# A change to a kernel

A Trainium2 kernel in raw Bass. Each change is traced through the code before it is run; then its result is given, and at the end why.

## The inputs

From the reference program:

~~~python
D_MODEL = 1024
BATCH = 1
SEQ = 128
DEPTH = 2
DEC_BATCH = 1
DEC_SEQ = 512
PAST_LEN = 256
GRID_W = 64
N_EVEN = (DEPTH + 1) // 2
N_ODD = DEPTH // 2
N_MOD = 9
D_FF = 2816
EPS = 1e-6
ROPE_BASE = 10000.0
NEG = -1e30
MLA_HEADS = 8
MLA_NOPE = 64
MLA_ROPE = 32
MLA_QK = MLA_NOPE + MLA_ROPE
MLA_V = 64
MLA_Q_LORA = 256
MLA_KV_LORA = 128
M_HEADS = 4
M_DK = 64
M_DV = 128
M_CHUNK = 128
S_HEADS = 16
S_KV_HEADS = 4
S_GROUP = S_HEADS // S_KV_HEADS
S_HEAD_DIM = 64
S_WINDOW = 128
S_BLOCK = 128
DENSE_Q_BLOCK = 128
DENSE_SWEEP_KEYS = 2048
EVEN_SPLITS = (MLA_Q_LORA, MLA_KV_LORA, MLA_ROPE, M_HEADS * M_DK, M_HEADS * M_DK, M_HEADS * M_DV, M_HEADS * M_DV, 4 * M_HEADS)
EVEN_SPLIT_IDX = tuple(int(v) for v in np.cumsum(EVEN_SPLITS)[:-1])
EVEN_IN = sum(EVEN_SPLITS)
EVEN_MIX = MLA_HEADS * MLA_V + M_HEADS * M_DV
ODD_IN = (S_HEADS + 2 * S_KV_HEADS) * S_HEAD_DIM
ODD_MIX = S_HEADS * S_HEAD_DIM
kernel_name = 'hybrid_mla_mlstm_swa_flow_step'
~~~

The reference program's inputs, by name, type and shape:

~~~text
x_prompt: float32 [1, 128, 1024]
x_sample: float32 [1, 512, 1024]
cache_mla_ckv: float32 [1, 1, 256, 128]
cache_mla_krope: float32 [1, 1, 256, 32]
state_mlstm_C: float32 [1, 1, 2, 4, 64, 128]
state_mlstm_n: float32 [1, 1, 2, 4, 64]
state_mlstm_m: float32 [1, 1, 2, 4]
cache_swa_k: float32 [1, 1, 4, 256, 64]
cache_swa_v: float32 [1, 1, 4, 256, 64]
c: float32 [1, 1024]
c_ctx: float32 [1024]
ada_w: float32 [2, 1024, 9216]
ada_b: float32 [2, 9216]
norm_g: float32 [2, 6, 1024]
ffn_w_gate: float32 [2, 2, 1024, 2816]
ffn_w_up: float32 [2, 2, 1024, 2816]
ffn_w_down: float32 [2, 2, 2816, 1024]
even_w_in: float32 [1, 1024, 1968]
mla_g_qa: float32 [1, 256]
mla_g_kva: float32 [1, 128]
mla_w_qb: float32 [1, 256, 768]
mla_w_kvb: float32 [1, 128, 1024]
mlstm_gate_b: float32 [1, 16]
mlstm_g_out: float32 [1, 512]
even_w_out: float32 [1, 1024, 1024]
odd_w_in: float32 [1, 1024, 1536]
swa_sink: float32 [1, 16]
odd_w_out: float32 [1, 1024, 1024]
~~~

## The kernel

This version passes the check below. Parts that the changes do not touch are left out, as marked.

~~~python
from contextlib import ExitStack
import concourse.bass as bass
from concourse import mybir
F32 = mybir.dt.float32
F32R = mybir.dt.float32r
BF16 = mybir.dt.bfloat16
ACT = mybir.ActivationFunctionType
ALU = mybir.AluOpType
AX = mybir.AxisListType
P = 128
D = 1024
KT = D // P
CTX, LAT = 128, 512
T = CTX + LAT
TH = T // 2
PAST = 256
FF = 2816
FT = FF // P
NMOD = 9
EPS = 1e-6
SLOT = 11 * P
MLA_HEADS, NOPE, ROPE, MLA_V, Q_LORA = 8, 64, 32, 64, 256
MLA_QK = NOPE + ROPE
M_HEADS, M_DK, M_DV = 4, 64, 128
CHUNKS = T // P
S_HEADS, KV_HEADS, HEAD = 16, 4, 64
KEYS = CTX + PAST + LAT
# ... lines 28 to 37 stand in the diff
        if f == 3:
            order += [("odd_in", 6, 8), ("odd_out", 4, 8)]
        order += [(f"gu{f}", FT, 8), (f"dn{f}", 8, 11)]
    for i, (name, blocks, tiles) in enumerate(order):
# ... lines 42 to 64 left out
def build(nc, io, upto=99):
    S = plan_stages()
    N_CHUNKS = max(s["base"] + 2 * s["blocks"] for s in S.values())
    with ExitStack() as ctx:
        def sb(name, shape, dt=F32):
            return ctx.enter_context(nc.sbuf_tensor(name, shape, dt))
        def sem(name):
            return ctx.enter_context(nc.semaphore(name))
        xT = sb("xT", [P, KT, T])
        w_raw = sb("w_raw", [P, 2, SLOT])
        w_hi = sb("w_hi", [P, 2, SLOT], F32R)
        w_lo = sb("w_lo", [P, 2, SLOT], F32R)
# ... lines 77 to 88 left out
        causal = sb("causal", [P, 2, P])
# ... lines 90 to 94 left out
        ps = ctx.enter_context(nc.psum_tensor("ps", [P, 8, 512], F32))
        with ExitStack() as scope:
            def asb(name, shape, dt=F32):
                return scope.enter_context(nc.sbuf_tensor(name, shape, dt))
            cond = asb("cond", [P, KT, 2])
            cond_silu = asb("cond_silu", [P, KT, 2])
            cond_hl = asb("cond_hl", [P, KT, P], F32R)
            mod_rows = asb("mod_rows", [P, 2, 512])
# ... lines 103 to 108 stand in the diff
            hx_hi = fsb("hx_hi", [P, KT, T], F32R)
            hx_lo = fsb("hx_lo", [P, KT, T], F32R)
            tmp = fsb("tmp", [P, 2, T])
# ... lines 112 to 119 left out
        with ExitStack() as scope:
            def esb(name, shape, dt=F32, s=scope):
                return s.enter_context(nc.sbuf_tensor(name, shape, dt))
# ... lines 123 to 129 left out
            with ExitStack() as even:
                pm = esb("pm", [P, 13, T], s=even)
# ... lines 132 to 140 left out
                with ExitStack() as ml:
                    vaug = esb("vaug", [P, CHUNKS, M_HEADS, 2 * P], s=ml)
                    ktok = esb("ktok", [P, CHUNKS, M_HEADS * M_DK], s=ml)
# ... lines 144 to 162 stand in the diff
                v_old = esb("v_old", [P, PAST // P, KV_HEADS // 2, 3, HEAD], s=odd)
                k_old = esb("k_old", [P, 2, PAST], s=odd)
                rope_o = esb("rope_o", [P, 2, LAT], s=odd)
# ... lines 166 to 171 left out
        with ExitStack() as scope:
            for name, shape in (("y_", [P, KT, T]), ("sq_", [P, 2, T]), ("ssq_", [P, T])):
                scope.enter_context(nc.sbuf_tensor(name, shape, F32))
# ... lines 175 to 177 left out
            w_kvb = scope.enter_context(nc.sbuf_tensor("w_kvb", [P, 2, MLA_HEADS * 64], F32))
            ckv_keys = scope.enter_context(nc.sbuf_tensor("ckv_keys", [P, KEYS], F32))
        with ExitStack() as scope:
# ... lines 181 to 194 stand in the diff
        msq_ready, rstd_ready = sem("msq_ready"), sem("rstd_ready")
        x_ready, xsq_ready, xsq_used = sem("x_ready"), sem("xsq_ready"), sem("xsq_used")
        pre_ready, hxhi_ready, hx_ready = sem("pre_ready"), sem("hxhi_ready"), sem("hx_ready")
        out_stored = sem("out_stored")
        proj_done = sem("proj_done")
        mix_loaded, mix_loaded2, mix_loaded3 = sem("mix_loaded"), sem("mix_loaded2"), sem("mix_loaded3")
        lora_sq, lora_sum, lora_rstd, lora_ready = sem("lora_sq"), sem("lora_sum"), sem("lora_rstd"), sem("lora_ready")
        built, built_act, built_dve = sem("built"), sem("built_act"), sem("built_dve")
        s_ready, max_done, diag_ready, st_ready = sem("s_ready"), sem("max_done"), sem("diag_ready"), sem("st_ready")
        sink_arg, sink_exp, sink_ready, attn_const = sem("sink_arg"), sem("sink_exp"), sem("sink_ready"), sem("attn_const")
        p_ready, pv_done, o_ready, o_scaled = sem("p_ready"), sem("pv_done"), sem("o_ready"), sem("o_scaled")
# ... lines 206 to 211 stand in the diff
        hm_sq, hm_sum, hm_rstd, hm_f, hm_hi, mix_ready = (sem("hm_sq"), sem("hm_sum"), sem("hm_rstd"), sem("hm_f"),
                                                         sem("hm_hi"), sem("mix_ready"))
        odd_swap, odd_rope = sem("odd_swap"), sem("odd_rope")
        chained = {}
        CONSTS = 9 * 16
# ... lines 217 to 219 left out
        def link(eng, chain, ins):
            chained[chain.name] = chained.get(chain.name, 0) + 1
            ins.then_inc(chain, 1)
            eng.wait_ge(chain, chained[chain.name])
        ada_w, ffn_gu, ffn_dn = io["ada_w"], io["ffn_gu"], io["ffn_dn"]
# ... lines 225 to 228 left out
        def split_hi(act, c, slot, tiles, wait_used=True):
            act.wait_ge(raw_ready[slot], (c // 2) * 16 + 16 if isinstance(c, int) else c * 8 + (16 - 8 * slot))
            if wait_used:
                act.wait_ge(w_used, c - 1)
            nc.scalar.copy(w_hi[:, slot, 0:tiles * P], w_raw[:, slot, 0:tiles * P]).then_inc(hi_done, 1)
        def split_lo(dve, c, slot, tiles, wait_used=True):
            dve.wait_ge(hi_done, c + 1)
            if wait_used:
                dve.wait_ge(w_used, c - 1)
            nc.vector.tensor_tensor(w_lo[:, slot, 0:tiles * P], w_raw[:, slot, 0:tiles * P],
                                    w_hi[:, slot, 0:tiles * P], ALU.subtract).then_inc(lo_done, 1)
        def mod_col(layer, idx, k, cond_i):
            j = (layer * NMOD + idx) * KT + k
            return mods[:, j, cond_i:cond_i + 1]
        SUBS = []
        for layer in range(2):
# ... lines 245 to 251 stand in the diff
            s["blocks_out"] = KT if s["kind"] == "ffn" else KT // 2
            chunk0 += 2 * (s["tiles_in"] + s["blocks_out"])
            gu0 += FT if s["kind"] == "ffn" else 0
# ... lines 255 to 260 left out
        def evacuated(i):
            a = sum(kind in BY_ACT for kind, _ in BUILD[:i])
            return a, i - a
# ... lines 264 to 271 stand in the diff
            def key_block(g, j):
                if layer == 0:
                    c = 0 if g["n"] < 0 else CTX + j * P
                    return kh[0:MLA_QK, g["h"], c:c + P]
                rs, p, local = slice(g["r"], g["r"] + 64), g["h"] // 2, g["local"][1] - g["local"][0]
# ... lines 277 to 282 left out
            def unit_scores(g, i):
# ... lines 284 to 286 left out
                bank = 2 * (u % 2)
# ... lines 288 to 479 left out
        def pe_mixer(pe, s):
# ... lines 481 to 542 left out
            for c in range(CHUNKS):
                if c >= 4:
                    pe.wait_ge(turn_act, 2 * (c - 3))
                pair = 2 * (c % 4)
# ... lines 547 to 551 left out
            pe.wait_ge(turn_act, 2 * CHUNKS)
            pe.wait_ge(rows_ready, 1)
            for c in range(CHUNKS):
                ins = nc.tensor.transpose(ps[:, 0, c * ROWS:(c + 1) * ROWS], rows[0:ROWS, 1, c * P:(c + 1) * P],
                                          ident[0:ROWS, 0:ROWS])
# ... lines 557 to 597 stand in the diff
        def act_mixer(act, s):
            if s["layer"] == 1:
                for c in range(CHUNKS):
# ... lines 601 to 615 left out
            for i, (kind, h) in enumerate(BUILD):
# ... lines 617 to 619 left out
                pair = i % 4
# ... lines 621 to 635 left out
            nc.scalar.activation(rows[0:ROWS, 5, :], rows[0:ROWS, 5, :], ACT.Ln, bias=one_col[0:ROWS, 0:1]).then_inc(gate_act, 1)
            for c in range(CHUNKS):
                act.wait_ge(turn_ready, c + 1)
                pair = 2 * (c % 4)
                nc.scalar.copy(ktok[:, c, :], ps[:, pair, 0:2 * P]).then_inc(turn_act, 1)
# ... lines 641 to 660 stand in the diff
            for h in range(M_HEADS):
                act.wait_ge(hm_f, h + 1)
                nc.scalar.copy(hx_hi[:, 4 + h, :], hm[:, h, :]).then_inc(hm_hi, 1)
        def dve_mixer(dve, s):
# ... lines 665 to 724 left out
            def seen(row, d, c):
                if d == 0:
                    return rows[0:M_HEADS, row, c * P:(c + 1) * P], rows[0:M_HEADS, row, (c + 1) * P - 1:(c + 1) * P]
                part = rows[32:32 + M_HEADS, row, c * P:(c + 1) * P]
# ... lines 729 to 753 left out
            for c in range(CHUNKS):
                nc.vector.tensor_scalar(rows3[R, 1, c * P:(c + 1) * P], rows[R, M, c * P:(c + 1) * P], -1.0,
                                        m_in[R, c:c + 1], ALU.mult, ALU.add)
            nc.vector.scalar_tensor_tensor(out=rows3[R, 2, :], in0=rows[R, B, :], scalar=-1.0, in1=rows[R, M, :],
# ... lines 758 to 816 stand in the diff
                nc.vector.tensor_tensor(hx_lo[:, 4 + h, :], hm[:, h, :], hx_hi[:, 4 + h, :].bitcast(F32),
                                        ALU.subtract).then_inc(mix_ready, 1)
        def sp_mixer_loads(sp, s):
            sp.wait_ge(w_used, s["chunk"])
            if s["layer"] == 0:
                sp.dma_start(w_qb[:], io["w_qb"]).then_inc(mix_loaded, 16)
                for h in range(MLA_HEADS):
                    sp.dma_start(kh[NOPE:MLA_QK, h, CTX:CTX + PAST], io["krope_old"]).then_inc(mix_loaded, 16)
# ... lines 825 to 829 left out
        def sp_mixer_loads2(sp, s):
            sp.wait_ge(w_used, s["chunk"] + 2 * s["tiles_in"])
            if s["layer"] == 0:
                for dst, name in ((rope_e, "rope_e"), (swap_e, "swap_e"), (pick_rows, "pick_rows"), (w_kvb, "w_kvb")):
                    sp.dma_start(dst[:], io[name]).then_inc(mix_loaded2, 16)
                sp.dma_start(ckv_keys[:, CTX:CTX + PAST], io["ckv_old"]).then_inc(mix_loaded2, 16)
                sp.wait_ge(lora_ready, 3)
                sp.dma_start(io["out_ckv"], ckv_keys[:, 0:CTX]).then_inc(out_stored, 16)
                sp.dma_start(io["out_krope"], pm[NOPE:MLA_QK, PM_GATES, 0:CTX]).then_inc(out_stored, 16)
# ... lines 839 to 845 stand in the diff
                sp.wait_ge(proj_done, 16 + 12)
                sp.dma_start(io["out_kv"], po[:, 8:12, 0:CTX]).then_inc(out_stored, 16)
        @block.sync
        def _(sp):
            for dst, name in ((cond, "cond"), (norm_g, "norm_g"), (ada_bias, "ada_b"), (pick, "pick"),
                              (neg_sink[:, 0:S_HEADS], "sinks"), (gains, "gains"), (row_bias, "row_bias"), (ident, "ident"),
                              (causal, "causal")):
                sp.dma_start(dst if name == "sinks" else dst[:], io[name]).then_inc(in_loaded, 16)
            def load(c, slot, src, tiles, wait=True):
# ... lines 855 to 873 stand in the diff
                    with sp.Fori(0, KT) as b:
                        for q in range(2):
                            load(2 * b + (chunk + q), q, ffn_dn[f, b, q], 11)
# ... lines 877 to 896 left out
        def _(act):
            act.wait_ge(in_loaded, CONSTS)
            act.wait_ge(const_ready, 1)
            nc.scalar.copy(ones_r[:], ones[:]).then_inc(attn_const, 1)
            nc.scalar.copy(ident_b[:], ident[:]).then_inc(attn_const, 1)
            for i in range(4):
                nc.scalar.copy(causal_b[:, :, i, :], causal[:]).then_inc(attn_const, 1)
            nc.scalar.activation(cond_silu[:], cond[:], ACT.Silu).then_inc(cond_act, 1)
# ... lines 905 to 925 stand in the diff
                def rms(count, sums, value):
                    act.wait_ge(sums, value)
                    link(act, act_chain, nc.scalar.activation(halves(rstd[:]), bank_pair(0), ACT.Ln,
                                                              bias=eps_col[:, 0:1], scale=1.0 / D))
                    nc.scalar.activation(rstd[:], rstd[:], ACT.Exp, scale=-0.5).then_inc(rstd_ready, 1)
# ... lines 931 to 937 stand in the diff
                            act.wait_ge(xsq_used, KT * n + k - 1)
                        nc.scalar.activation(tmp[:, k % 2, :], xT[:, k, :], ACT.Square).then_inc(xsq_ready, 1)
                squares(n)
                rms(2 * n, xsq_used, KT * (n + 1))
                for k in range(KT):
                    act.wait_ge(pre_ready, KT * n + k + 1)
                    for ci, (a, b) in enumerate(GROUPS):
                        last = nc.scalar.activation(hx_hi[:, k, a:b], tmp[:, k % 2, a:b], ACT.Identity,
# ... lines 946 to 1012 left out
        def _(dve):
# ... lines 1014 to 1016 left out
            nc.vector.memset(sink_half[:], 0.0).then_inc(dve_chain, 1)
            chained[dve_chain.name] = 1
            dve.wait_ge(dve_chain, 1)
            nc.vector.memset(sink_half[:, 1, :], 1.0)
            nc.vector.memset(one_col[:], 1.0).then_inc(const_ready, 1)
# ... lines 1022 to 1045 stand in the diff
                    for ci in range(2):
                        j = (layer * NMOD + 3 * sub + 1) * KT
                        last = nc.vector.scalar_tensor_tensor(out=mods[:, j:j + KT, ci], in0=mods[:, j:j + KT, ci],
# ... lines 1049 to 1051 left out
                        last = nc.vector.scalar_tensor_tensor(out=mods[:, j:j + KT, ci], in0=mods[:, j:j + KT, ci],
                                                              scalar=1.0 if sub == 1 else 0.5,
                                                              in1=norm_g[:, layer, 2 * sub + 1, :],
# ... lines 1055 to 1061 stand in the diff
                def scaled(k):
                    if k >= 2:
                        dve.wait_ge(hx_ready, KT * n + k - 1)
                    for ci, (a, b) in enumerate(GROUPS):
                        last = nc.vector.scalar_tensor_tensor(out=tmp[:, k % 2, a:b], in0=xT[:, k, a:b],
# ... lines 1067 to 1069 left out
                def low(k):
                    dve.wait_ge(hxhi_ready, KT * n + k + 1)
                    for ci, (a, b) in enumerate(GROUPS):
                        last = nc.vector.scalar_tensor_tensor(out=hx_lo[:, k, a:b], in0=tmp[:, k % 2, a:b],
# ... lines 1074 to 1136 left out
                def gated(k):
                    for ci, (a, b) in enumerate(GROUPS):
                        last = nc.vector.scalar_tensor_tensor(out=yb[:, k, a:b], in0=yb[:, k, a:b],
# ... lines 1140 to 1142 left out
                def added(k):
                    dve.wait_ge(y_scaled, KT * n + k + 1)
                    nc.vector.tensor_tensor(xT[:, k, :], xT[:, k, :], yb[:, k, :], ALU.add).then_inc(x_ready, 1)
# ... lines 1146 to 1148 left out
                    added(k - 1)
                added(KT - 1)
        @block.tensor
# ... lines 1152 to 1180 stand in the diff
                        pe.wait_ge(hx_ready, wait_k + t + 1)
                    wh = w_hi[:, q, t * P:(t + 1) * P]
                    wl = w_lo[:, q, t * P:(t + 1) * P]
                    k = k0 + t
                    for w, a in ((wh, hi), (wh, lo), (wl, hi)):
                        for h in range(2):
                            last = nc.tensor.matmul(ps[:, out_bank + h, 0:TH], w, a[:, k, h * TH:(h + 1) * TH],
# ... lines 1188 to 1194 stand in the diff
                for k in range(KT):
                    pe.wait_ge(xsq_ready, KT * n + k + 1)
                    for h in range(2):
                        last = nc.tensor.matmul(ps[:, h, 0:TH], ones[:], tmp[:, k % 2, h * TH:(h + 1) * TH],
                                                start=(k == 0), stop=(k == KT - 1))
                    last.then_inc(xsq_used, 1)
# ... lines 1201 to 1250 left out
                for h in range(2):
                    last = nc.tensor.matmul(ps[:, h, 0:TH], ones[:], sums[:, h * TH:(h + 1) * TH],
# ... lines 1253 to 1255 left out
def lay_out(inp):
# ... lines 1257 to 1263 left out
    b = f["ada_b"].reshape(2 * NMOD * KT, P).T
    out["ada_b"] = c(np.stack([b, b], -1))
    pick = np.zeros((P, 2), np.float32)
# ... lines 1267 to 1274 stand in the diff
    w = f["ffn_w_down"].reshape(4, 2, 11, P, KT, P).transpose(0, 4, 1, 3, 2, 5)
    out["ffn_dn"] = c(w).reshape(4, KT, 2, P, SLOT)
    def tiles(w):
# ... lines 1278 to 1331 left out
    st = np.zeros((2, M_HEADS, M_DK, 2 * P), np.float32)
# ... lines 1333 to 1344 left out
    order = [4 * (2 * p + half) + m for p in range(2) for m in range(4) for half in range(2)]
# ... lines 1346 to 1361 left out
    st = r["out_state"].reshape(2, M_DK, 2, 2, 2 * P).transpose(2, 3, 0, 1, 4).reshape(1, 1, 2, M_HEADS, M_DK, 2 * P)
# ... lines 1363 to 1371 left out
    io = {k[3:]: nc.dram_tensor(k, v.shape, mybir.dt.from_np(v.dtype), kind="ExternalInput").ap()
          for k, v in arrays.items()}
    for name, shape in OUTS.items():
        io[name] = nc.dram_tensor("res_" + name, shape, F32, kind="ExternalOutput").ap()
# ... lines 1376 to 1378 left out
~~~

## The check

Each version is built for the chip and then run in the instruction-level simulator with its race detector on. The run must end, and the outputs must be finite and agree with the reference within bounds. A version can fail by a data race, a semaphore race, a deadlock, NaN or inf, wrong values, a read of memory that it has not written, or a refusal by the build. The simulator fills memory that was never written with NaN and refuses most reads of bytes that still belong to an earlier tile.

## Change 1, to the kernel above

~~~diff
--- before.py
+++ after.py
@@ -28,10 +28,12 @@
 NEG = -1e30
 ROWS = 36
 PM_GATES, PM_Q, PM_K, PM_V, PM_O = 0, 1, 3, 5, 9
+ADA_GROUPS = 2 * NMOD * D // 512
+ADA_SLOTS = 4
 GROUPS = ((0, CTX), (CTX, T))
 def plan_stages():
     stages, first = {}, 0
-    order = [("ada", 2 * 18 * 2, 8)]
+    order = []
     for f in range(4):
         if f == 1:
             order += [("even_in", 8, 8), ("even_out", 4, 8)]
@@ -103,6 +105,9 @@
             pick = asb("pick", [P, 2])
             ada_bias = asb("ada_bias", [P, 2 * NMOD * KT, 2])
             norm_g = asb("norm_g", [P, 2, 6, KT])
+            ada_raw = asb("ada_raw", [P, ADA_SLOTS, KT, 512])
+            ada_hi = asb("ada_hi", [P, 2, KT, 512], F32R)
+            ada_lo = asb("ada_lo", [P, 2, KT, 512], F32R)
         with ExitStack() as scope:
             def fsb(name, shape, dt=F32):
                 return scope.enter_context(nc.sbuf_tensor(name, shape, dt))
@@ -144,19 +149,16 @@
                     onehot = esb("onehot", [P, 8, P], s=ml)
                     rows3 = esb("rows3", [P, 3, T], s=ml)
                     acol = esb("acol", [P, CHUNKS, ROWS], s=ml)
-                    decay = esb("decay", [P, T], s=ml)
-                    weigh = esb("weigh", [P, T], s=ml)
-                    g_inter = esb("g_inter", [P, T], s=ml)
-                    floor_m = esb("floor_m", [P, T], s=ml)
-                    q_inter = esb("q_inter", [P, 2, T], s=ml)
-                    k_w = esb("k_w", [P, CHUNKS, M_DK], s=ml)
+                    decay = esb("decay", [P, LAT], s=ml)
+                    q_inter = esb("q_inter", [P, 2, 2, LAT], s=ml)
+                    k_w = esb("k_w", [P, 4, M_DK], s=ml)
                     state = esb("state", [P, 5, 2 * P], s=ml)
                     state0 = esb("state0", [P, 2, 2, 2 * P], s=ml)
                     state_out = esb("state_out", [P, 2, 2, 2 * P], s=ml)
                     with ExitStack() as early:
                         rows = esb("rows", [P, 6, T], s=early)
                     hm = esb("hm", [P, M_HEADS, T], s=ml)
-                    hs = esb("hs", [P, T], s=ml)
+                    hs = esb("hs", [P, LAT], s=ml)
             with ExitStack() as odd:
                 po = esb("po", [P, 12, T], s=odd)
                 v_new = esb("v_new", [P, CHUNKS, KV_HEADS // 2, 3, HEAD], s=odd)
@@ -181,14 +183,22 @@
             scope.enter_context(nc.sbuf_tensor("hx_hi_mla", [P, KT // 2, T], F32))
             with ExitStack() as part:
                 out_e = part.enter_context(nc.sbuf_tensor("out_e", [P, 2, 2, 512], F32))
+            with ExitStack() as part:
+                weigh = part.enter_context(nc.sbuf_tensor("weigh", [P, 2, LAT], F32))
             scope.enter_context(nc.sbuf_tensor("hx_rest", [P, KT, T], F32))
-            diag_e = scope.enter_context(nc.sbuf_tensor("diag_e", [P, 4, 4, P], F32R))
-        in_loaded = sem("in_loaded")
+            with ExitStack() as part:
+                diag_e = part.enter_context(nc.sbuf_tensor("diag_e", [P, 4, 4, P], F32R))
+            with ExitStack() as part:
+                g_inter = part.enter_context(nc.sbuf_tensor("g_inter", [P, 2, LAT], F32))
+                floor_m = part.enter_context(nc.sbuf_tensor("floor_m", [P, 2, LAT], F32))
+        in_loaded, x_loaded = sem("in_loaded"), sem("x_loaded")
         const_ready = sem("const_ready")
         raw_ready = [sem("raw_ready0"), sem("raw_ready1")]
         hi_done, lo_done, w_used = sem("hi_done"), sem("lo_done"), sem("w_used")
         act_chain, dve_chain, y_scaled = sem("act_chain"), sem("dve_chain"), sem("y_scaled")
         cond_act, cond_ready = sem("cond_act"), sem("cond_ready")
+        ada_loaded = [sem(f"ada_loaded{q}") for q in range(ADA_SLOTS)]
+        ada_hi_done, ada_lo_done, ada_used = sem("ada_hi_done"), sem("ada_lo_done"), sem("ada_used")
         row_ready, col_ready, mod_added, mods_ready = sem("row_ready"), sem("col_ready"), sem("mod_added"), sem("mods_ready")
         silu_done, mul_done, hhi_done, block_free = sem("silu_done"), sem("mul_done"), sem("hhi_done"), sem("block_free")
         sq_ready, ssq_done = sem("sq_ready"), sem("ssq_done")
@@ -206,6 +216,7 @@
         ohi_done, o_done = sem("ohi_done"), sem("o_done")
         gate_act, gate_rows, rows_ready = sem("gate_act"), sem("gate_rows"), sem("rows_ready")
         turn_ready, turn_act, turn_dve = sem("turn_ready"), sem("turn_act"), sem("turn_dve")
+        m_ready = sem("m_ready")
         kq_ready, decay_arg, decay_ready = sem("kq_ready"), sem("decay_arg"), sem("decay_ready")
         weigh_ready, gain_ready, state_ready = sem("weigh_ready"), sem("gain_ready"), sem("state_ready")
         numden_ready, head_done = sem("numden_ready"), sem("head_done")
@@ -245,7 +256,7 @@
             SUBS += [dict(kind="ffn", f=2 * layer, layer=layer, idx=0), dict(kind="mix", layer=layer, idx=3),
                      dict(kind="ffn", f=2 * layer + 1, layer=layer, idx=6)]
         SUBS = SUBS[:upto]
-        chunk0, gu0 = S["ada"]["blocks"] * 2, 0
+        chunk0, gu0 = 0, 0
         for s in SUBS:
             s.update(chunk=chunk0, gu0=gu0)
             s["tiles_in"] = {"ffn": FT, "mix": 8 if s["layer"] == 0 else 6}[s["kind"]]
@@ -264,8 +275,23 @@
         QPOS = {h: BUILD.index(("q", h)) for h in range(MLA_HEADS)}
         def pair_flat(i):
             return ps[:, 2 * i:2 * i + 2, :].rearrange("p b c -> p (b c)")
-        def seq_dir(i):
-            return i // 2, i % 2
+        ML_UNITS = [(None, parity) for parity in range(2)] + [(h, d) for h in range(M_HEADS) for d in range(2)]
+        def ml_blocks(unit):
+            if unit[0] is None:
+                return [(h, d, 0) for d in range(2) for h in (unit[1], unit[1] + 2)]
+            return [(unit[0], unit[1], c) for c in range(1, CHUNKS)]
+        def ml_rows(unit):
+            r = 64 * ((unit[1] if unit[0] is None else unit[0]) % 2)
+            return slice(r, r + 64)
+        def ml_order(d):
+            return (1, 2, 3, 4) if d == 0 else (4, 3, 2, 1)
+        M_BANK, G_BANK, FLOOR_BANK, KQ_BANK, NUM_BANK = 0, 1, 2, 3, 4
+        def gain_cols(j):
+            return ps[:, G_BANK + j // 2, (j % 2) * 2 * P:(j % 2 + 1) * 2 * P]
+        def scratch(h):
+            if h < 3:
+                return q_inter[:].rearrange("p a b t -> p (a b t)")[:, h * T:(h + 1) * T]
+            return g_inter[:].rearrange("p a t -> p (a t)")[:, 0:T]
         def pe_attention(pe, layer):
             steps = attention_plan(layer)
             prob, diag = (prob_e, prob_o)[layer], (diag_e, diag_o)[layer]
@@ -557,41 +583,60 @@
             ins.then_inc(turn_ready, 1)
             pe.wait_ge(turn_act, 2 * CHUNKS + 1)
             pe.wait_ge(mix_loaded3, 32)
-            for i in range(2 * M_HEADS):
-                h, d = seq_dir(i)
-                r = 64 * (h % 2)
-                if i >= 1:
-                    pe.wait_ge(head_done, i)
-                for j, pair in ((0, 0), (1, 2), (2, 3)):
-                    flat = pair_flat(pair)
-                    for a, b in ((0, 512), (512, T)):
-                        ins = nc.tensor.matmul(flat[:, a:b], onehot[0:ROWS, 4 * d + h, :], rows3[0:ROWS, j, a:b],
-                                               start=True, stop=True)
-                flat = pair_flat(1)
-                for c in range(CHUNKS):
-                    ins = nc.tensor.matmul(flat[:, c * P:(c + 1) * P], pm[r:r + 64, PM_K + h // 2, c * P:(c + 1) * P],
-                                           pm[r:r + 64, PM_Q + h // 2, c * P:(c + 1) * P], start=True, stop=True)
-                ins.then_inc(kq_ready, 1)
-                pe.wait_ge(weigh_ready, i + 1)
-                for j, c in enumerate((0, 1, 2, 3) if d == 0 else (0, 4, 3, 2)):
-                    ins = nc.tensor.matmul(pair_flat(2)[r:r + 64, j * 2 * P:(j + 1) * 2 * P], k_w[:, c, :],
-                                           vaug[:, c, h, :], start=True, stop=True)
+            def first(u):
+                (head, d), rs = ML_UNITS[u], ml_rows(ML_UNITS[u])
+                def spread(row, bank):
+                    if head is None:
+                        for b, (h, d_b, _) in enumerate(ml_blocks(ML_UNITS[u])):
+                            ins = nc.tensor.matmul(ps[:, bank, b * P:(b + 1) * P], onehot[0:ROWS, 4 * d_b + h, :],
+                                                   rows3[0:ROWS, row, 0:CTX], start=True, stop=True)
+                        return ins
+                    return nc.tensor.matmul(ps[:, bank, :], onehot[0:ROWS, 4 * d + head, :], rows3[0:ROWS, row, CTX:T],
+                                            start=True, stop=True)
+                if u:
+                    pe.wait_ge(decay_arg, u)
+                spread(0, M_BANK).then_inc(m_ready, 1)
+                if u:
+                    pe.wait_ge(weigh_ready, u)
+                for b, (h, _, c) in enumerate(ml_blocks(ML_UNITS[u])):
+                    nc.tensor.matmul(ps[:, KQ_BANK, b * P:(b + 1) * P], pm[rs, PM_K + h // 2, c * P:(c + 1) * P],
+                                     pm[rs, PM_Q + h // 2, c * P:(c + 1) * P], start=True, stop=True)
+                if u:
+                    pe.wait_ge(state_ready, u)
+                spread(1, G_BANK)
+                spread(2, FLOOR_BANK).then_inc(kq_ready, 1)
+            first(0)
+            for u, (head, d) in enumerate(ML_UNITS):
+                rs = ml_rows(ML_UNITS[u])
+                pe.wait_ge(weigh_ready, u + 1)
+                if head is None:
+                    gains_of = [(h, 0, b, b) for b, (h, _, _) in enumerate(ml_blocks(ML_UNITS[u]))]
+                else:
+                    gains_of = [(head, c, c - 1, j) for j, c in enumerate(ml_order(d)[0:3])]
+                for h, c, b, j in gains_of:
+                    ins = nc.tensor.matmul(gain_cols(j)[rs], k_w[:, b, :], vaug[:, c, h, :], start=True, stop=True)
                 ins.then_inc(gain_ready, 1)
-                pe.wait_ge(state_ready, i + 1)
-                for c in range(CHUNKS):
-                    cols = slice(c * P, (c + 1) * P)
-                    for pair, vs, st in ((0, vaug[:, c, h, 0:P], state[:, c, 0:P]), (1, vaug[:, c, h, P:], state[:, c, P:])):
-                        nc.tensor.matmul(pair_flat(pair)[:, cols], vs, weigh[:, cols], start=True, stop=(c == 0))
+                if u + 1 < len(ML_UNITS):
+                    first(u + 1)
+                pe.wait_ge(state_ready, u + 1)
+                if u >= 2:
+                    pe.wait_ge(head_done, u - 1)
+                for b, (h, _, c) in enumerate(ml_blocks(ML_UNITS[u])):
+                    cols = slice(b * P, (b + 1) * P)
+                    for which in range(2):
+                        part = slice(which * P, (which + 1) * P)
+                        out = ps[:, NUM_BANK + 2 * (u % 2) + which, cols]
+                        ins = nc.tensor.matmul(out, vaug[:, c, h, part], weigh[:, u % 2, cols], start=True, stop=(c == 0))
                         if c > 0:
-                            ins = nc.tensor.matmul(pair_flat(pair)[:, cols], st, q_inter[:, h % 2, cols], start=False,
+                            ins = nc.tensor.matmul(out, state[:, c, part], q_inter[:, h % 2, d, cols], start=False,
                                                    stop=True)
                 ins.then_inc(numden_ready, 1)
-            pe.wait_ge(head_done, 2 * M_HEADS)
+            pe.wait_ge(head_done, len(ML_UNITS))
             for h in range(M_HEADS):
                 pe.wait_ge(hm_sq, h + 1)
                 for n in range(2):
                     ins = nc.tensor.matmul(ps[:, 2 * h + n, 0:TH], ones[:],
-                                           (decay, weigh, g_inter, floor_m)[h][:, n * TH:(n + 1) * TH],
+                                           scratch(h)[:, n * TH:(n + 1) * TH],
                                            start=True, stop=True)
                 ins.then_inc(hm_sum, 1)
             pe.wait_ge(mix_ready, M_HEADS)
@@ -641,20 +686,20 @@
                 nc.scalar.copy(vaug[:, c, :, 0:P], ps[:, pair + 1, :].rearrange("p (h v) -> p h v", v=P)).then_inc(turn_act, 1)
             act.wait_ge(turn_ready, CHUNKS + 1)
             nc.scalar.copy(acol[:].rearrange("p c r -> p (c r)"), ps[:, 0, 0:CHUNKS * ROWS]).then_inc(turn_act, 1)
-            for i in range(2 * M_HEADS):
-                act.wait_ge(kq_ready, i + 1)
-                if i >= 1:
-                    act.wait_ge(head_done, i)
-                nc.scalar.activation(g_inter[:], pair_flat(2)[:, 0:T], ACT.Exp)
-                nc.scalar.activation(floor_m[:], pair_flat(3)[:, 0:T], ACT.Exp).then_inc(gate_act, 1)
-                act.wait_ge(decay_arg, i + 1)
+            for u in range(len(ML_UNITS)):
+                act.wait_ge(decay_arg, u + 1)
                 nc.scalar.activation(decay[:], decay[:], ACT.Exp).then_inc(decay_ready, 1)
-            act.wait_ge(head_done, 2 * M_HEADS)
+                act.wait_ge(kq_ready, u + 1)
+                if u >= 2:
+                    act.wait_ge(head_done, u - 1)
+                nc.scalar.activation(g_inter[:, u % 2, :], ps[:, G_BANK, :], ACT.Exp)
+                nc.scalar.activation(floor_m[:, u % 2, :], ps[:, FLOOR_BANK, :], ACT.Exp).then_inc(gate_act, 1)
+            act.wait_ge(head_done, len(ML_UNITS))
             for h in range(M_HEADS):
-                nc.scalar.activation((decay, weigh, g_inter, floor_m)[h][:], hm[:, h, :], ACT.Square).then_inc(hm_sq, 1)
+                nc.scalar.activation(scratch(h), hm[:, h, :], ACT.Square).then_inc(hm_sq, 1)
             for h in range(M_HEADS):
                 act.wait_ge(hm_sum, h + 1)
-                out = (decay, weigh, g_inter, floor_m)[h][:]
+                out = scratch(h)
                 link(act, act_chain, nc.scalar.activation(halves(out), bank_pair(h), ACT.Ln, bias=eps_col[:, 0:1],
                                                           scale=1.0 / M_DV))
                 nc.scalar.activation(out, out, ACT.Exp, scale=-0.5).then_inc(hm_rstd, 1)
@@ -758,59 +803,81 @@
                                            op0=ALU.mult, op1=ALU.subtract).then_inc(rows_ready, 1)
             dve.wait_ge(turn_act, 2 * CHUNKS + 1)
             dve.wait_ge(mix_loaded3, 32)
-            for i in range(2 * M_HEADS):
-                h, d = seq_dir(i)
-                r = 64 * (h % 2)
-                rs = slice(r, r + 64)
-                row = 32 * d + h
-                dve.wait_ge(kq_ready, i + 1)
-                for c in range(CHUNKS):
-                    cols = slice(c * P, (c + 1) * P)
-                    ins = nc.vector.scalar_tensor_tensor(out=decay[:, cols], in0=pair_flat(0)[:, cols],
-                                                         scalar=acol[:, c, row:row + 1], in1=causal[:, d, :],
+            def weights(u):
+                (head, d), rs, blocks = ML_UNITS[u], ml_rows(ML_UNITS[u]), ml_blocks(ML_UNITS[u])
+                dve.wait_ge(m_ready, u + 1)
+                for b, (h, d_b, c) in enumerate(blocks):
+                    cols, row = slice(b * P, (b + 1) * P), 32 * d_b + h
+                    ins = nc.vector.scalar_tensor_tensor(out=decay[:, cols], in0=ps[:, M_BANK, cols],
+                                                         scalar=acol[:, c, row:row + 1], in1=causal[:, d_b, :],
                                                          op0=ALU.add, op1=ALU.add)
                 ins.then_inc(decay_arg, 1)
-                dve.wait_ge(gate_act, 1 + i + 1)
-                nc.vector.tensor_tensor(q_inter[rs, h % 2, :], pm[rs, PM_Q + h // 2, :], g_inter[rs, :], ALU.mult)
-                dve.wait_ge(decay_ready, i + 1)
-                nc.vector.scalar_tensor_tensor(out=weigh[:], in0=pair_flat(1)[:, 0:T], scalar=M_DK ** -0.5,
+                dve.wait_ge(gate_act, 1 + u + 1)
+                if head is not None:
+                    nc.vector.tensor_tensor(q_inter[rs, head % 2, d, :], pm[rs, PM_Q + head // 2, CTX:T],
+                                            g_inter[rs, u % 2, :], ALU.mult)
+                dve.wait_ge(decay_ready, u + 1)
+                nc.vector.scalar_tensor_tensor(out=weigh[:, u % 2, :], in0=ps[:, KQ_BANK, :], scalar=M_DK ** -0.5,
                                                in1=decay[:], op0=ALU.mult, op1=ALU.mult)
-                for c in range(CHUNKS):
-                    last = (c + 1) * P - 1 if d == 0 else c * P
-                    ins = nc.vector.tensor_scalar(k_w[:, c, :], ktok[:, c, h * M_DK:(h + 1) * M_DK],
+                for b, (h, d_b, c) in enumerate(blocks):
+                    last = (b + 1) * P - 1 if d_b == 0 else b * P
+                    ins = nc.vector.tensor_scalar(k_w[:, b, :], ktok[:, c, h * M_DK:(h + 1) * M_DK],
                                                   decay[:, last:last + 1], M_DK ** -0.5, ALU.mult, ALU.mult)
                 ins.then_inc(weigh_ready, 1)
-                order = (1, 2, 3, 4) if d == 0 else (4, 3, 2, 1)
-                nc.vector.tensor_copy(state[rs, order[0], :], state0[rs, d, h // 2, :]).then_inc(dve_chain, 1)
-                chained[dve_chain.name] += 1
-                dve.wait_ge(dve_chain, chained[dve_chain.name])
-                dve.wait_ge(gain_ready, i + 1)
-                nc.vector.tensor_copy(state_out[rs, d, h // 2, :], pair_flat(2)[rs, 0:2 * P])
+            def states(u):
+                (head, d), rs = ML_UNITS[u], ml_rows(ML_UNITS[u])
+                if head is None:
+                    dve.wait_ge(gain_ready, u + 1)
+                    nc.vector.tensor_copy(state_out[rs].rearrange("p d a v -> p d (a v)"),
+                                          ps[rs, G_BANK:G_BANK + 2, :]).then_inc(state_ready, 1)
+                    return
+                order = ml_order(d)
+                link(dve, dve_chain, nc.vector.tensor_copy(state[rs, order[0], :], state0[rs, d, head // 2, :]))
+                dve.wait_ge(gain_ready, u + 1)
                 for j in range(3):
                     c, nxt = order[j], order[j + 1]
-                    last = (c + 1) * P - 1 if d == 0 else c * P
+                    last = c * P - 1 if d == 0 else (c - 1) * P
                     ins = nc.vector.scalar_tensor_tensor(out=state[rs, nxt, :], in0=state[rs, c, :],
-                                                         scalar=g_inter[rs, last:last + 1],
-                                                         in1=pair_flat(2)[rs, (j + 1) * 2 * P:(j + 2) * 2 * P],
-                                                         op0=ALU.mult, op1=ALU.add)
+                                                         scalar=g_inter[rs, u % 2, last:last + 1],
+                                                         in1=gain_cols(j)[rs], op0=ALU.mult, op1=ALU.add)
                     if j < 2:
                         link(dve, dve_chain, ins)
                 ins.then_inc(state_ready, 1)
-                dve.wait_ge(numden_ready, i + 1)
-                link(dve, dve_chain, nc.vector.tensor_tensor(hs[:], pair_flat(1)[:, 0:T], floor_m[:], ALU.max))
-                link(dve, dve_chain, nc.vector.scalar_tensor_tensor(out=hs[:], in0=pair_flat(1)[:, 0:T], scalar=-1.0,
-                                                                    in1=hs[:], op0=ALU.mult, op1=ALU.max))
+            def divisor(u):
+                den = ps[:, NUM_BANK + 2 * (u % 2) + 1, :]
+                dve.wait_ge(numden_ready, u + 1)
+                if u:
+                    dve.wait_ge(head_done, u)
+                link(dve, dve_chain, nc.vector.tensor_tensor(hs[:], den, floor_m[:, u % 2, :], ALU.max))
+                link(dve, dve_chain, nc.vector.scalar_tensor_tensor(out=hs[:], in0=den, scalar=-1.0, in1=hs[:],
+                                                                    op0=ALU.mult, op1=ALU.max))
+            def quotient(u):
+                head, d = ML_UNITS[u]
+                num = ps[:, NUM_BANK + 2 * (u % 2), :]
                 link(dve, dve_chain, nc.vector.reciprocal(hs[:], hs[:]))
-                if d == 0:
-                    nc.vector.tensor_tensor(hm[:, h, :], pair_flat(0)[:, 0:T], hs[:], ALU.mult).then_inc(head_done, 1)
+                if head is None:
+                    link(dve, dve_chain, nc.vector.tensor_tensor(hs[:], num, hs[:], ALU.mult))
+                    by = hs[:].rearrange("p (d h t) -> p d h t", h=2, t=P)
+                    nc.vector.tensor_tensor(hm[:, d:M_HEADS:2, 0:CTX], by[:, 0], by[:, 1], ALU.add).then_inc(head_done, 1)
+                elif d == 0:
+                    nc.vector.tensor_tensor(hm[:, head, CTX:T], num, hs[:], ALU.mult).then_inc(head_done, 1)
                 else:
-                    link(dve, dve_chain, nc.vector.tensor_tensor(hs[:], pair_flat(0)[:, 0:T], hs[:], ALU.mult))
-                    nc.vector.tensor_tensor(hm[:, h, :], hm[:, h, :], hs[:], ALU.add).then_inc(head_done, 1)
+                    link(dve, dve_chain, nc.vector.tensor_tensor(hs[:], num, hs[:], ALU.mult))
+                    nc.vector.tensor_tensor(hm[:, head, CTX:T], hm[:, head, CTX:T], hs[:], ALU.add).then_inc(head_done, 1)
+            for u in range(len(ML_UNITS)):
+                weights(u)
+                if u:
+                    divisor(u - 1)
+                states(u)
+                if u:
+                    quotient(u - 1)
+            divisor(len(ML_UNITS) - 1)
+            quotient(len(ML_UNITS) - 1)
             for h in range(M_HEADS):
                 dve.wait_ge(hm_rstd, h + 1)
                 link(dve, dve_chain, nc.vector.scalar_tensor_tensor(
                     out=hm[:, h, :], in0=hm[:, h, :], scalar=gains[:, 3 + h:4 + h],
-                    in1=(decay, weigh, g_inter, floor_m)[h][:], op0=ALU.mult, op1=ALU.mult))
+                    in1=scratch(h), op0=ALU.mult, op1=ALU.mult))
                 nc.vector.tensor_tensor(hm[:, h, :], hm[:, h, :], pm[:, PM_O + h, :], ALU.mult).then_inc(hm_f, 1)
             for h in range(M_HEADS):
                 dve.wait_ge(hm_hi, h + 1)
@@ -839,7 +906,7 @@
                 sp.wait_ge(o_done, len(MLA_GROUPS))
                 sp.dma_start(onehot[0:ROWS], io["onehot"]).then_inc(mix_loaded3, 16)
                 sp.dma_start(state0[:], io["state0"]).then_inc(mix_loaded3, 16)
-                sp.wait_ge(head_done, 8)
+                sp.wait_ge(head_done, len(ML_UNITS))
                 sp.dma_start(io["out_state"], state_out[:]).then_inc(out_stored, 16)
                 sp.dma_start(io["out_m"], m_in[0:ROWS, 6:7]).then_inc(out_stored, 16)
             else:
@@ -855,19 +922,22 @@
                 if wait:
                     sp.wait_ge(lo_done, c - 1)
                 sp.dma_start(w_raw[:, slot, 0:tiles * P], src).then_inc(raw_ready[slot], 16)
-            st = S["ada"]
-            for q in range(2):
-                load(q, q, ada_w[q], 8, wait=False)
-            with sp.Fori(1, st["blocks"]) as b:
-                for q in range(2):
-                    load(2 * b + q, q, ada_w[2 * b + q], 8)
+            for q in range(ADA_SLOTS):
+                sp.dma_start(ada_raw[:, q], ada_w[q]).then_inc(ada_loaded[q], 16)
             for k in range(KT):
-                sp.dma_start(xT[:, k, :], io["x"][:, k, :]).then_inc(in_loaded, 16)
-            chunk = st["blocks"] * 2
+                sp.dma_start(xT[:, k, :], io["x"][:, k, :]).then_inc(x_loaded, 16)
+            with sp.Fori(1, ADA_GROUPS // ADA_SLOTS) as i:
+                for q in range(ADA_SLOTS):
+                    sp.wait_ge(ada_lo_done, 8 * i + (2 * q - 6))
+                    sp.dma_start(ada_raw[:, q], ada_w[4 * i + q]).then_inc(ada_loaded[q], 16)
+            chunk = 0
             for s in SUBS:
                 if s["kind"] == "ffn":
                     f = s["f"]
-                    with sp.Fori(0, FT) as b:
+                    if chunk == 0:
+                        for q in range(2):
+                            load(q, q, ffn_gu[f, 0, q], 8, wait=False)
+                    with sp.Fori(int(chunk == 0), FT) as b:
                         for q in range(2):
                             load(2 * b + (chunk + q), q, ffn_gu[f, b, q], 8)
                     chunk += 2 * FT
@@ -905,21 +975,30 @@
             act.wait_ge(cond_act, 1)
             act.wait_ge(cond_ready, 1)
             nc.scalar.copy(cond_hl[:, :, 0:2], cond_silu[:]).then_inc(cond_act, 1)
+            def ada_split(g, q, peeled=False):
+                act.wait_ge(ada_loaded[q], 16 if peeled else 4 * g + (16 - 4 * q))
+                if not (peeled and q < 2):
+                    act.wait_ge(ada_used, g - 1)
+                for e in range(2):
+                    ks = slice(4 * e, 4 * e + 4)
+                    nc.scalar.copy(ada_hi[:, q % 2, ks, :], ada_raw[:, q, ks, :]).then_inc(ada_hi_done, 1)
+            def ada_rows(g, q, peeled=False):
+                act.wait_ge(ada_used, g + 1)
+                if not (peeled and q < 2):
+                    act.wait_ge(col_ready, g - 1)
+                nc.scalar.copy(mod_rows[:, q % 2, :], ps[:, q % 2, :]).then_inc(row_ready, 1)
+            for q in range(ADA_SLOTS):
+                ada_split(q, q, peeled=True)
+                if q:
+                    ada_rows(q - 1, q - 1, peeled=True)
+            with act.Fori(1, ADA_GROUPS // ADA_SLOTS) as i:
+                for q in range(ADA_SLOTS):
+                    ada_split(4 * i + q, q)
+                    ada_rows(4 * i + (q - 1), (q - 1) % 4)
+            ada_rows(ADA_GROUPS - 1, 3)
             for q in range(2):
                 split_hi(act, q, q, 8, wait_used=False)
-            def ada_group(g, par, last_tiles):
-                for q in (2, 3):
-                    split_hi(act, 4 * g + q, q % 2, 8)
-                for q in (4, 5):
-                    split_hi(act, 4 * g + q, q % 2, last_tiles)
-                act.wait_ge(w_used, 4 * g + 4)
-                nc.scalar.copy(mod_rows[:, par, :], ps[:, par, :]).then_inc(row_ready, 1)
-            with act.Fori(0, 17) as i:
-                for par in range(2):
-                    ada_group(2 * i + par, par, 8)
-            ada_group(34, 0, 8)
-            ada_group(35, 1, 8)
-            chunk = S["ada"]["blocks"] * 2
+            chunk = 0
             n_rstd = 0
             for si, s in enumerate(SUBS):
                 n = si
@@ -931,7 +1010,7 @@
                 def squares(n):
                     for k in range(KT):
                         if n == 0:
-                            act.wait_ge(in_loaded, CONSTS + 16 * KT)
+                            act.wait_ge(x_loaded, 16 * KT)
                         else:
                             act.wait_ge(x_ready, KT * (n - 1) + k + 1)
                         if KT * n + k >= 2:
@@ -1022,24 +1101,31 @@
             dve.wait_ge(cond_act, 2)
             nc.vector.tensor_tensor(cond_hl[:, :, 2:4], cond_silu[:], cond_hl[:, :, 0:2].bitcast(F32),
                                     ALU.subtract).then_inc(cond_ready, 1)
-            for q in range(2):
-                split_lo(dve, q, q, 8, wait_used=False)
-            def ada_group(g, par, last_tiles):
-                for q in (2, 3):
-                    split_lo(dve, 4 * g + q, q % 2, 8)
-                for q in (4, 5):
-                    split_lo(dve, 4 * g + q, q % 2, last_tiles)
+            def ada_split(g, q):
+                for e in range(2):
+                    dve.wait_ge(ada_hi_done, 2 * g + (e + 1))
+                    ks = slice(4 * e, 4 * e + 4)
+                    nc.vector.tensor_tensor(ada_lo[:, q % 2, ks, :], ada_raw[:, q, ks, :],
+                                            ada_hi[:, q % 2, ks, :].bitcast(F32), ALU.subtract).then_inc(ada_lo_done, 1)
+            def ada_add(g, q):
                 dve.wait_ge(col_ready, g + 1)
-                cols = ps[:, 2 + par, 0:8].rearrange("p (j c) -> p j c", c=2)
+                cols = ps[:, 2 + q % 2, 0:8].rearrange("p (j c) -> p j c", c=2)
                 nc.vector.tensor_tensor(mods[:, bass.ds(4 * g, 4), :], cols, ada_bias[:, bass.ds(4 * g, 4), :],
                                         ALU.add).then_inc(mod_added, 1)
             dve.wait_ge(in_loaded, CONSTS)
-            with dve.Fori(0, 17) as i:
-                for par in range(2):
-                    ada_group(2 * i + par, par, 8)
-            ada_group(34, 0, 8)
-            ada_group(35, 1, 8)
-            dve.wait_ge(mod_added, 36)
+            for q in range(ADA_SLOTS):
+                ada_split(q, q)
+                if q >= 2:
+                    ada_add(q - 2, q)
+            with dve.Fori(1, ADA_GROUPS // ADA_SLOTS) as i:
+                for q in range(ADA_SLOTS):
+                    ada_split(4 * i + q, q)
+                    ada_add(4 * i + (q - 2), q)
+            for q in range(2):
+                ada_add(ADA_GROUPS - 2 + q, q)
+            for q in range(2):
+                split_lo(dve, q, q, 8, wait_used=False)
+            dve.wait_ge(mod_added, ADA_GROUPS)
             nc.vector.tensor_scalar(neg_sink[:, S_HEADS:], neg_sink[:, 0:S_HEADS], -HEAD ** 0.5, None, ALU.mult)
             for layer in range(2):
                 for sub in range(3):
@@ -1055,7 +1141,7 @@
                                                               op0=ALU.mult, op1=ALU.mult)
             last.then_inc(mods_ready, 1)
             dve.wait_ge(mods_ready, 1)
-            chunk = S["ada"]["blocks"] * 2
+            chunk = 0
             for si, s in enumerate(SUBS):
                 n = si
                 dve.wait_ge(rstd_ready, 2 * n + 1)
@@ -1152,29 +1238,35 @@
         def _(pe):
             pe.wait_ge(const_ready, 2)
             pe.wait_ge(cond_ready, 2)
-            def ada_group(g, par, first=False):
-                for q in range(4):
-                    pe.wait_ge(lo_done, 4 * g + (q + 1))
-                    for kk in range(2):
-                        k = 2 * q + kk
-                        for part in (w_hi, w_lo):
-                            last = nc.tensor.matmul(ps[:, par, :], cond_hl[:, k, :],
-                                                    part[:, q % 2, kk * 512:(kk + 1) * 512],
-                                                    start=(k == 0 and part is w_hi), stop=(k == KT - 1 and part is w_lo))
-                    last.then_inc(w_used, 1)
+            def ada_products(g, q, peeled=False):
+                if not (peeled and q < 2):
+                    pe.wait_ge(row_ready, g - 1)
+                for k in range(KT):
+                    if k % 4 == 0:
+                        pe.wait_ge(ada_lo_done, 2 * g + (k // 4 + 1))
+                    for part in (ada_hi, ada_lo):
+                        last = nc.tensor.matmul(ps[:, q % 2, :], cond_hl[:, k, :], part[:, q % 2, k, :],
+                                                start=(k == 0 and part is ada_hi),
+                                                stop=(k == KT - 1 and part is ada_lo))
+                last.then_inc(ada_used, 1)
+            def ada_columns(g, q, peeled=False):
                 pe.wait_ge(row_ready, g + 1)
-                if not first:
-                    pe.wait_ge(mod_added, g)
+                if not (peeled and q < 2):
+                    pe.wait_ge(mod_added, g - 1)
                 for j in range(4):
-                    last = nc.tensor.matmul(ps[:, 2 + par, 2 * j:2 * j + 2], mod_rows[:, par, j * P:(j + 1) * P],
+                    last = nc.tensor.matmul(ps[:, 2 + q % 2, 2 * j:2 * j + 2], mod_rows[:, q % 2, j * P:(j + 1) * P],
                                             pick[:], start=True, stop=True)
                 last.then_inc(col_ready, 1)
-            ada_group(0, 0, first=True)
-            ada_group(1, 1)
-            with pe.Fori(1, 18) as i:
-                for par in range(2):
-                    ada_group(2 * i + par, par)
-            pe.wait_ge(mod_added, 36)
+            for q in range(ADA_SLOTS):
+                ada_products(q, q, peeled=True)
+                if q:
+                    ada_columns(q - 1, q - 1, peeled=True)
+            with pe.Fori(1, ADA_GROUPS // ADA_SLOTS) as i:
+                for q in range(ADA_SLOTS):
+                    ada_products(4 * i + q, q)
+                    ada_columns(4 * i + (q - 1), (q - 1) % 4)
+            ada_columns(ADA_GROUPS - 1, 3)
+            pe.wait_ge(mod_added, ADA_GROUPS)
             def product(out_bank, q, hi, lo, k0, tiles, first, last_chunk, wait_k=None):
                 for t in range(tiles):
                     if wait_k is not None:
@@ -1188,7 +1280,7 @@
                                                     start=(first and t == 0 and w is wh and a is hi),
                                                     stop=(last_chunk and t == tiles - 1 and w is wl))
                 last.then_inc(w_used, 1)
-            chunk = S["ada"]["blocks"] * 2
+            chunk = 0
             n_free = 0
             for si, s in enumerate(SUBS):
                 n = si
@@ -1267,8 +1359,8 @@
     pick[[0, 2], 0] = 1
     pick[[1, 3], 1] = 1
     out["pick"] = pick
-    w = f["ada_w"].reshape(2, 4, 2, P, 18, 512).transpose(0, 4, 1, 3, 2, 5)
-    out["ada_w"] = c(w).reshape(144, P, 1024)
+    w = f["ada_w"].reshape(2, KT, P, ADA_GROUPS // 2, 512).transpose(0, 3, 2, 1, 4)
+    out["ada_w"] = c(w).reshape(ADA_GROUPS, P, KT, 512)
     def gu(w):
         return w.reshape(4, KT, P, FT, P).transpose(0, 3, 2, 1, 4)
     out["ffn_gu"] = c(np.stack([gu(f["ffn_w_gate"]), gu(f["ffn_w_up"])], 2)).reshape(4, FT, 2, P, 1024)
~~~

### Trace

1. Hunks in order.
- `ADA_GROUPS` = 36, `ADA_SLOTS` = 4; "ada" leaves the stage plan; `chunk0`/`chunk` become 0.
- New `ada_raw`, `ada_hi`, `ada_lo` in the ada scope.
- mLSTM buffers resized; `weigh`, `g_inter`, `floor_m` moved to overlay scopes.
- New semaphores `x_loaded`, `ada_loaded[0..3]`, `ada_hi_done`, `ada_lo_done`, `ada_used`, `m_ready`.
- `ML_UNITS` (10 units), banks M=0, G=1, FLOOR=2, KQ=3, NUM=4..7, `gain_cols`, `scratch`.
- PE, ACT, DVE mLSTM loops pipelined; `head_done` target 10.
- SP, ACT, DVE, PE ada loops rewritten; first ffn loads peeled.
- Host `ada_w` becomes [36, P, KT, 512].

2. Space. `ada_raw` is 4·8·512·4 = 64 KiB, `ada_hi` and `ada_lo` 32 KiB each: 128 KiB. The visible outer tensors are `xT` 20 KiB and three weight buffers of 11 KiB; the ada scope adds about 10 KiB more. That gives about 191 KiB plus lines 77 to 94, which are left out, so the total cannot be formed. The ml scope shrinks: `q_inter` grows 5→8 KiB, `decay`, `hs`, `k_w` shrink, and three 2.5 KiB buffers leave.

3. Ada loads. SP trip i=1, q=0 waits `ada_lo_done` ≥ 2, both halves of group 0; i=8, q=3 waits 64, group 31, the previous user of slot 3. Lo follows hi through `ada_hi_done`, so both readers are done. ACT waits `4*g + 16 - 4*q`: g=4, q=0 gives 32; g=35, q=3 gives 144 = 9 loads. One semaphore per slot, and the next increment sits behind the lo wait.

4. Hi and lo slots. ACT `ada_split(g)` waits `ada_used` ≥ g−1, so PE products g−2 are complete; they waited `ada_lo_done` 2(g−2)+2, covering DVE's read of that `ada_hi` slot. DVE's `ada_lo` write follows `ada_hi_done` 2g+1, hence also products g−2.

5. Ada PSUM. Products g write bank g%2 after `row_ready` ≥ g−1, ACT's copy of g−2. `ada_rows(g)` waits `ada_used` g+1 and `col_ready` g−1 before reusing `mod_rows`. At loop q=0, (q−1)%4 = 3 has the odd parity of 4i−1. Columns g wait `mod_added` g−1 for bank 2+g%2. `ada_add(q-2, q)` keeps parity. Cycle test: PE P(g), C(g−1); P(g) needs lo(g), which needs hi(g), which needs P(g−2); DVE issued add(g−3) before split(g), needing C(g−3), already issued. C(35) needs `mod_added` 34, add(33), issued in the last trip. No cycle.

6. First ffn chunks. Loads 0 and 1 are peeled; `Fori(1, FT)` chunk 2 waits `lo_done` ≥ 1. ACT and DVE pre-split chunks 0, 1 after the ada phase, matching the old lookahead that split chunks 144, 145. `raw_ready` restarts at 16 for c=0, 1. The ffn consumers are left out. `in_loaded` now ends at 144, and x has its own count 128.

7. Banks 1, 2 in the mLSTM. PE order: first(0), gains(0), first(1), numden(0), gains(1). Gains(u) wait `weigh_ready` u+1; `weights(u)` waited `gate_act` u+2, and ScalarE is a FIFO whose second exp carries the increment, after reading banks 1, 2. `first(u+1)` waits `state_ready` u+1 before overwriting them. Bank 0 is guarded by `decay_arg`, bank 3 by `weigh_ready`. The first `spread` follows `turn_act` 11, ACT's read of bank 0.

8. `decay`. DVE write → `decay_arg` → ACT exp → `decay_ready` → DVE reads. Is the rewrite in `weights(u+1)` ordered after the `k_w` reads? `m_ready` u+2 comes from first(u+1), issued after PE waited `weigh_ready` u+1. Closed through PE.

9. `state`. The copy in `states(u)` writes `state[rs, order[0]]`, and numden(u−1) reads `state[:, c, part]` on all partitions. DVE runs `divisor(u-1)`, waiting `numden_ready` u, before `states(u)`. `q_inter[rs, head%2, d]` is reused by unit u+4, long after. Who writes the other 64 partitions of `state` and `q_inter`? No printed line does; the old code read the same full-partition pattern, so a clearing must sit in omitted lines. Whether it covers the new four-dimensional `q_inter` cannot be seen.

10. `weigh`, `k_w`, gates. `weigh[u%2]` is written in `weights(u)` after `divisor(u-2)` waited `numden_ready` u−1. `k_w` is rewritten after `states(u-1)` waited `gain_ready`. ACT writes `g_inter`/`floor_m[u%2]` after `head_done` u−1 (quotient u−2) and `kq_ready` u+1. numden(u) waits `head_done` u−1 for banks 4+2(u%2).

11. Cycle test. weights(u) needs `gate_act`(u), needing `kq_ready` u+1, needing states(u−1), and `head_done` u−1 from quotient(u−2); both precede weights(u) on DVE. numden(u−1) needs `state_ready` u and quotient(u−3). states(u) needs gains(u), issued after numden(u−1). divisor(u−1) waits `head_done` u−1, already posted. No deadlock.

12. Accumulation. Each numden block does start then accumulate in its own columns before the next start; the Trainium skill, PSUM — Partial Sum Buffer, says a first matmul clears only bits, so closed groups keep their data. KQ matmuls of one unit share `rs`, one row tile per bank; the next unit's follow a `weigh_ready` wait.

13. Indices. Context blocks for parity p: (p,0), (p+2,0), (p,1), (p+2,1). Gains j=0..3 fill bank 1 then 2; `state_out[rs]` as d, (a v) matches a = h//2. `by` is (d h t), added into `hm[:, p:4:2, 0:CTX]`. Latent c=1: `last` = 127 for d=0, column block c−1; for d=1, c=4 gives 384. `k_w[:, c-1]` matches the block. Ada layout: transposed to (layer, group, P, k, 512), read as `part[:, q%2, k, :]`. Consistent.

14. Overlays. `weigh` (4 KiB) overlays `out_e`; `g_inter`, `floor_m` (8 KiB) overlay `diag_e` (8 KiB). First writers follow `kq_ready`, behind `mix_loaded3` 32, behind `o_done` of all MLA groups. Each name is written before being read. The o_done details are left out.

15. `scratch`. h=0..2 use 1920 of 2048 `q_inter` elements, h=3 640 of 1024 in `g_inter`. ACT writes after `head_done` 10, which follows numden(9) and all `g_inter` reads. `hm` overlays `rows`; quotient(0) comes long after `rows_ready` and the transposes. `hm` read-modify in d=1 follows links after the d=0 write, and divisor(u) waited `head_done` u.

16. Weighing. No printed line shows a fault. Residual risks lie in unseen lines: the SBUF total in step 2, the clearing in step 9, the overlay placement in step 14. The riskiest visible access is the rewrite of banks 1, 2 in `first(u+1)`, closed by `pe.wait_ge(state_ready, u)`. The forecast is a pass.

Verdict before the run: it passes the check (chance of passing: 66 in 100).

### Result

The version passed the check.

## Why change 1 passed

A near version failed with a data race:

~~~text
PsumBankConflict: PSUM bank conflict (core 0): PE WRITE(ps) and the earlier PE WRITE(ps) both use PSUM bank 3, partitions 0-31, and nothing orders them: the earlier instruction is PE instruction #5044 and engine PE is only synchronized with PE instructions through #5039. PSUM collision: two Tensor Engine matmuls from different row tiles (stationary operands at SBUF partitions 0 and 64, tiling mode 64x128) write the same PSUM bank quadrant (partitions 0-127 and 0-127) without ordering. The PE array runs different row tiles of one tiling mode concurrently; on trn2 this is NRT error 1004 (PSUM_COLLISION) at 4 or more fp32 columns per matmul and silently wrong sums at 1-2 columns.
[cut]
~~~

From that version to this one (the hunks that bear on the fault; 6 others are left out):

~~~diff
--- before.py
+++ after.py
@@ -276,7 +276,12 @@
         def pair_flat(i):
             return ps[:, 2 * i:2 * i + 2, :].rearrange("p b c -> p (b c)")
-        ML_UNITS = [(None, d) for d in range(2)] + [(h, d) for h in range(M_HEADS) for d in range(2)]
-        def ml_blocks(h):
-            return [(hh, 0) for hh in range(M_HEADS)] if h is None else [(h, c) for c in range(1, CHUNKS)]
+        ML_UNITS = [(None, parity) for parity in range(2)] + [(h, d) for h in range(M_HEADS) for d in range(2)]
+        def ml_blocks(unit):
+            if unit[0] is None:
+                return [(h, d, 0) for d in range(2) for h in (unit[1], unit[1] + 2)]
+            return [(unit[0], unit[1], c) for c in range(1, CHUNKS)]
+        def ml_rows(unit):
+            r = 64 * ((unit[1] if unit[0] is None else unit[0]) % 2)
+            return slice(r, r + 64)
         def ml_order(d):
             return (1, 2, 3, 4) if d == 0 else (4, 3, 2, 1)
@@ -580,9 +585,9 @@
             pe.wait_ge(mix_loaded3, 32)
             def first(u):
-                head, d = ML_UNITS[u]
+                (head, d), rs = ML_UNITS[u], ml_rows(ML_UNITS[u])
                 def spread(row, bank):
                     if head is None:
-                        for h in range(M_HEADS):
-                            ins = nc.tensor.matmul(ps[:, bank, h * P:(h + 1) * P], onehot[0:ROWS, 4 * d + h, :],
+                        for b, (h, d_b, _) in enumerate(ml_blocks(ML_UNITS[u])):
+                            ins = nc.tensor.matmul(ps[:, bank, b * P:(b + 1) * P], onehot[0:ROWS, 4 * d_b + h, :],
                                                    rows3[0:ROWS, row, 0:CTX], start=True, stop=True)
                         return ins
@@ -594,6 +599,5 @@
                 if u:
                     pe.wait_ge(weigh_ready, u)
-                for b, (h, c) in enumerate(ml_blocks(head)):
-                    rs = slice(64 * (h % 2), 64 * (h % 2) + 64)
+                for b, (h, _, c) in enumerate(ml_blocks(ML_UNITS[u])):
                     nc.tensor.matmul(ps[:, KQ_BANK, b * P:(b + 1) * P], pm[rs, PM_K + h // 2, c * P:(c + 1) * P],
                                      pm[rs, PM_Q + h // 2, c * P:(c + 1) * P], start=True, stop=True)
~~~

The tightest spot is bank 3 (`KQ_BANK`). The key-query matmuls contract over 64 partitions, `pm[rs, PM_K + h // 2, ...]`, so `rs` picks the PE row tile. The deciding rule comes from the Trainium skill, PSUM — Partial Sum Buffer: two row tiles may not write one bank × quadrant at once, and software must order them. The message agrees.

The near version's context unit held all four heads and recomputed `rs = slice(64 * (h % 2), ...)` per block. It issued start partitions 0, 64, 0, 64 into four column ranges of bank 3 with no wait between them. That fits the message: bank 3, operands at partitions 0 and 64, tiling 64x128. The pair is likely heads 0 and 1 of unit 0.

The passing version groups context units by parity, `(unit[1], unit[1] + 2)`, and takes one `rs = ml_rows(...)` per unit, so a unit's four matmuls share a row tile. Where the tile changes between units, `pe.wait_ge(weigh_ready, u)` orders them. That count follows `gate_act`, which follows `kq_ready`, posted by a matmul issued after the previous unit's key-query matmuls; the Trainium skill, TensorE: Matmul & The Clock Gate, has matmuls completing in program order.

The kernel before the change ran one head per trip behind `pe.wait_ge(head_done, i)`. A chip run: not run.

The trace in hindsight. Step 12 decided it: one `rs` per unit, `weigh_ready` between units. Step 16 ranked banks 1, 2 riskiest; the near run failed on bank 3.

Step 9's "No printed line does" is false for `state`: odd-head units write `state[64:128]` and even-head units `state[0:64]`. It holds at the first read, in unit 2, for `q_inter` and for `state[64:128]`. Step 2 also misses `causal`, an outer tensor of 1 KiB whose line is printed, so lines 77 to 94 are not all left out and the partial sum is about 192 KiB. The other counts recompute.

Steps 2, 6, 9, 14 and 15 rested on left-out lines; step 9's clearing was a guess. The pass settles, for the build and simulator, that space suffices, those partitions are written before use, and the overlays do not race.

To carry over. When a change packs several 64-row matmuls into one PSUM bank, list each operand's start partition. Matmuls of one tiling mode from different row tiles need separate banks or quadrants, or a completion wait or an explicit drain between them, even on disjoint columns.
